# A change to a kernel

A Trainium2 kernel in raw Bass. Each change is traced through the code before it is run; then its result is given, and at the end why.

## The inputs

From the reference program:

~~~python
D_MODEL = 1024
BATCH = 1
SEQ = 512
DEPTH = 1
EXPAND = 2
D_MIX = EXPAND * D_MODEL
HEAD_DIM = 64
D_SSM = D_MIX // 2
D_ATT = D_MIX - D_SSM
H_SSM = D_SSM // HEAD_DIM
H_ATT = D_ATT // HEAD_DIM
SSM_GROUPS = 2
SSM_HPG = H_SSM // SSM_GROUPS
D_STATE = 128
CONV_K = 4
CONV_DIM = D_SSM + 2 * SSM_GROUPS * D_STATE
SSD_CHUNK = 128
DT_MIN = 0.001
DT_MAX = 0.1
ATT_BLOCK = 128
N_EXPERT_GROUPS = 4
EXPERTS_PER_GROUP = 8
N_EXPERTS = N_EXPERT_GROUPS * EXPERTS_PER_GROUP
D_EXPERT = D_MODEL // 4
TOP_K_IN_GROUP = 2
EPS = 1e-6
OFF_Z = 0
OFF_XBC = OFF_Z + D_SSM
OFF_DT = OFF_XBC + CONV_DIM
OFF_Q = OFF_DT + H_SSM
OFF_K = OFF_Q + D_ATT
OFF_V = OFF_K + D_ATT
OFF_F = OFF_V + D_ATT
IN_COLS = OFF_F + H_ATT
kernel_name = "hybrid_ssd_fox_hmoe"
_drawn_inputs = setup_inputs
def setup_inputs(seed: int = 0) -> dict:
    key = jax.random.key(seed)
    ks = jax.random.split(key, 24)
    f32 = jnp.float32
    nrm = lambda k, shp, sc: (jax.random.normal(k, shp, f32) * sc).astype(f32)
    gain = lambda k, shp: 1.0 + 0.05 * jax.random.normal(k, shp, f32)
    dt0 = jnp.exp(jax.random.uniform(ks[5], (DEPTH, H_SSM), f32, np.log(DT_MIN), np.log(DT_MAX)))
    return {
        "x": jax.random.normal(ks[0], (BATCH, SEQ, D_MODEL), f32),
        "norm_mix_w": gain(ks[1], (DEPTH, D_MODEL)),
        "w_in": nrm(ks[2], (DEPTH, D_MODEL, IN_COLS), D_MODEL ** -0.5),
        "conv_w": nrm(ks[3], (DEPTH, CONV_K, CONV_DIM), CONV_K ** -0.5),
        "conv_b": nrm(ks[4], (DEPTH, CONV_DIM), 0.01),
        "dt_bias": dt0 + jnp.log(-jnp.expm1(-dt0)),
        "a_log": jnp.log(jax.random.uniform(ks[6], (DEPTH, H_SSM), f32, 1.0, 16.0)),
        "d_skip": gain(ks[7], (DEPTH, H_SSM)),
        "ssm_norm_w": gain(ks[8], (DEPTH, D_SSM)),
        "q_norm_w": gain(ks[9], (DEPTH, HEAD_DIM)),
        "k_norm_w": gain(ks[10], (DEPTH, HEAD_DIM)),
        "fox_f_bias": 3.0 + 0.5 * jax.random.normal(ks[11], (DEPTH, H_ATT), f32),
        "att_out_norm_w": gain(ks[12], (DEPTH, D_ATT)),
        "w_out": nrm(ks[13], (DEPTH, D_MIX, D_MODEL), D_MIX ** -0.5),
        "norm_ffn_w": gain(ks[14], (DEPTH, D_MODEL)),
        "w_router_group": nrm(ks[15], (DEPTH, D_MODEL, N_EXPERT_GROUPS), D_MODEL ** -0.5),
        "b_router_group": nrm(ks[16], (DEPTH, N_EXPERT_GROUPS), 0.01),
        "w_router_expert": nrm(ks[17], (DEPTH, D_MODEL, N_EXPERTS), D_MODEL ** -0.5),
        "b_router_expert": nrm(ks[18], (DEPTH, N_EXPERTS), 0.01),
        "w_expert_gate": nrm(ks[19], (DEPTH, N_EXPERTS, D_MODEL, D_EXPERT), D_MODEL ** -0.5),
        "w_expert_up": nrm(ks[20], (DEPTH, N_EXPERTS, D_MODEL, D_EXPERT), D_MODEL ** -0.5),
        "w_expert_down": nrm(ks[21], (DEPTH, N_EXPERTS, D_EXPERT, D_MODEL), D_EXPERT ** -0.5),
    }
def setup_inputs(seed=0):
    import zlib
    import numpy as np
    out = dict(_drawn_inputs(seed))
    spreads = {}
    factors = {'conv_b': 4.764, 'b_router_group': 7.827, 'b_router_expert': 6.448}
    for name, (base, spread) in spreads.items():
        noise = np.random.default_rng([zlib.crc32(name.encode()), seed]).standard_normal(out[name].shape)
        drawn = base * np.exp(spread * noise) if base else spread * noise
        out[name] = __import__('jax').numpy.asarray(drawn.astype(out[name].dtype))
    for name, factor in factors.items():
        out[name] = (out[name] * factor).astype(out[name].dtype)
    return out
~~~

## The kernel

This version passes the check below. Parts that the changes do not touch are left out, as marked.

~~~python
from contextlib import ExitStack
import concourse.bass as bass
from concourse import mybir
ALU = mybir.AluOpType
ACT = mybir.ActivationFunctionType
AX = mybir.AxisListType.X
F32 = mybir.dt.float32
F32R = mybir.dt.float32r
BF16 = mybir.dt.bfloat16
I32 = mybir.dt.int32
P = 128
D = 1024
T = 512
TC = T // P
KC = D // P
H = 16
HD = 64
DS = 1024
CONV_K = 4
OFF_Z, OFF_XBC = 0, DS
OFF_DT = OFF_XBC + DS + 512
OFF_Q = OFF_DT + H
OFF_K = OFF_Q + DS
OFF_V = OFF_K + DS
OFF_F = OFF_V + DS
NG, NEG = 4, 8
NE = NG * NEG
DE = 256
EPS = 1e-6
MASKED = -1e30
CAP = 64
NPAIR = NE // 2
ROUNDS = T // CAP
NGU, NDN = 3, 4
NO_ROW = 4 * T
BLK = 512
RAW = 6
HL = 10
BLOCKS = ([("xbc", 2), ("xbc", 0), ("xbc", 1), ("z", 0), ("z", 1), ("q", 0), ("q", 1), ("k", 0), ("k", 1),
           ("v", 0), ("v", 1), ("so", 0), ("so", 1), ("ao", 0), ("ao", 1)])
NSLOT = len(BLOCKS) * KC
N_XBC, N_Z, N_QK, N_V, N_SO, N_AO, N_END = 0, 12, 20, 36, 44, 52, 60
SSD_OUT = {3: (0, 1, 2), 4: (3, 4, 5), 5: (6, 7)}
FEAT = [8, 9, 10, 11, 0, 1, 2, 3, 4, 5, 6, 7]
TRANSPOSED = [n for n in range(12) if FEAT[n] < 10]
T_X, T_QK, T_SY, T_P, T_AY, T_XN, T_END = 8, 18, 34, 42, 106, 114, 122
NU = TC * H
CV_MIX, CV_SSM, CV_ATT, CV_TAP, CV_CB, CV_Q, CV_K, CV_N = 0, 8, 16, 24, 72, 84, 85, 86
def hybrid_layer(nc, x, norm_mix_w, w_in, conv_w, conv_b, dt_bias, a_log, d_skip, ssm_norm_w, q_norm_w, k_norm_w,
# ... lines 50 to 52 left out
    xn_dram = nc.dram_tensor("xn_rows", [T, D], F32).ap()
    slots_dram = nc.dram_tensor("slots", [T * NE, 4], I32).ap()
    slots_by_pos = slots_dram.rearrange("(s e) w -> s (e w)", e=NE)
    with ExitStack() as ctx:
        uid = [0]
        def sb(name, shape, dt=F32, where=ctx):
            return where.enter_context(nc.sbuf_tensor("s_" + name, shape, dt))
        def overlay(name, kbytes, *groups):
            got = {}
            for group in groups:
                with ExitStack() as inner:
                    for n, shape, dt in group:
                        got[n] = sb(n, shape, dt, inner)
            sb(name, [P, kbytes * 256])
            return got
        sems = {}
        def sem(name):
            if name not in sems:
                sems[name] = ctx.enter_context(nc.semaphore(name))
            return sems[name]
# ... lines 73 to 108 left out
        crow = sb("crow", [96, T], BF16)
        cvec = sb("cvec", [P, CV_N])
        qkw = sb("qkw", [P, 1])
        eps = sb("eps", [P, 1])
        brow = sb("brow", [P, 32])
        alog, dskip = sb("alog", [P, H]), sb("dskip", [P, H])
        rbias = sb("rbias", [P, NG + NE])
        sp, lf, cum, tot = (sb(n, [P, TC, 32]) for n in ("sp", "lf", "cum", "tot"))
        ncum, ecum, dte, etot = (sb(n, [P, TC, H]) for n in ("ncum", "ecum", "dte", "etot"))
        ea = sb("ea", [P, H])
        ssq, rln, rx = (sb(n, [P, 4]) for n in ("ssq", "rln", "rx"))
        yss, yln, rs_s = (sb(n, [P, 4]) for n in ("yss", "yln", "rs_s"))
        ass, aln, rs_a = (sb(n, [P, 4]) for n in ("ass", "aln", "rs_a"))
        fss, fln, rf = (sb(n, [P, 4]) for n in ("fss", "fln", "rf"))
        qss, qr = (sb(n, [P, 16, 8]) for n in ("qss", "qr"))
        nmax, rsum, rinv = (sb(n, [P, NU]) for n in ("nmax", "rsum", "rinv"))
        iota = sb("iota", [P, NE])
        tok = sb("tok", [P, TC])
        lgT, wr = m["lgT"], m["wr"]
        per_token = sb("per_token", [P, 11, TC])
        inv, gi, gm, zg, pg, m1, i1, m2, i2, e2, e21 = (per_token[:, i, :] for i in range(11))
        goh, gex = sb("goh", [P, TC, NG]), sb("gex", [P, TC, NG])
        eid = sb("eid", [P, 2, TC])
        place = sb("place", [P, 2, TC])
        dest_i = sb("dest_i", [P, 2, TC], I32)
        pay = sb("pay", [P, 2, TC, 4], I32)
        most = sb("most", [P, 1])
        most_i = sb("most_i", [P, 1], I32)
        slots = m["slots"]
        slot = m["slot"]
        spare = sb("spare", [1, 1])
        ps = [ctx.enter_context(nc.psum_tensor(f"bank{i}", [P, 512], F32)) for i in range(8)]
        raw, wh, wl = m["raw"], m["wh"], m["wl"]
        xin, hTf, hTh, hTl = m["xin"], m["hTf"], m["hTh"], m["hTl"]
        qT, kT, X, ya = m["qT"], m["kT"], m["X"], m["ya"]
        Btm, BC, up, acc, xs = m["Btm"], m["BC"], m["up"], m["acc"], m["xs"]
        dec, M, Xs, Hst, y, yo, cbs = (m[n] for n in ("dec", "M", "Xs", "Hst", "y", "yo", "cbs"))
        Pe, PT, yTf = m["Pe"], m["PT"], m["yTf"]
        V = X
        wdtf, cb3, vecs, u, ab, ew, w1, rw, cor, res = (
            m[n] for n in ("wdtf", "cb3", "vecs", "u", "ab", "ew", "w1", "rw", "cor", "res"))
        lg, gsel, sel, sel2, oh, t8 = (m[n] for n in ("lg", "gsel", "sel", "sel2", "oh", "t8"))
        E12, t12, occ, xn = (m[n] for n in ("E12", "t12", "occ", "xn"))
        def heads(ap, n=HD):
            return ap.rearrange("p (h d) -> p h d", d=n)
        def over(ap, *shape):
            return ap.unsqueeze(len(ap.shape)).broadcast_to(list(shape))
        def slot_source(i):
            kind, j = BLOCKS[i // KC]
            k = i % KC
            if kind in ("so", "ao"):
                r = (DS if kind == "ao" else 0) + k * P
                return w_out[r:r + P, j * BLK:(j + 1) * BLK]
            c = {"xbc": OFF_XBC, "z": OFF_Z, "q": OFF_Q, "k": OFF_K, "v": OFF_V}[kind] + j * BLK
            return w_in[k * P:(k + 1) * P, c:c + BLK]
        def pass_read(eng, n):
            if n < N_Z:
                eng.wait_ge(sem("up_copied"), n + 1)
            elif n < N_QK:
                eng.wait_ge(sem("z_silu"), n - N_Z + 1)
            elif n < N_V:
                eng.wait_ge(sem("qk_scaled"), n - N_QK + 1)
            elif n < N_SO:
                eng.wait_ge(sem("v_copied"), n - N_V + 1)
            else:
                eng.wait_ge(sem("residual_added"), n - N_SO + 1)
        def slot_read(eng, i):
            b, k = divmod(i, KC)
            if k < KC - 1:
                eng.wait_ge(sem("slot_used"), b * (KC - 1) + k + 1)
            else:
                eng.wait_ge(sem("pass_done"), 4 * b + 4)
        def low_made(eng, what, i):
            eng.wait_ge(sem(f"{what}_low_{'dve' if i % 2 else 'pool'}"), i // 2 + 1)
        def low_part(eng, what, i, low, full, high):
            eng.wait_ge(sem(what + "_high"), i + 1)
            eng.tensor_tensor(low, full, high.bitcast(F32), ALU.subtract)\
                .then_inc(sem(f"{what}_low_{'dve' if i % 2 else 'pool'}"), 1)
        def weight_low(eng, i):
            low_part(eng, "w", i, wl[:, i % HL, :], raw[:, i % RAW, :], wh[:, i % HL, :])
        def input_low(eng, k):
            low_part(eng, "hT", k, hTl[:, k, :], hTf[:, k, :], hTh[:, k, :])
        def output_low(eng, k, group):
            hi, lo = ((m["syTh"], m["syTl"]), (m["ayTh"], m["ayTl"]))[group]
            low_part(eng, "yT", group * KC + k, lo[:, k, :], yTf[:, k % 2, :], hi[:, k, :])
        def slots_after(n):
            b, j = divmod(n, 4)
            first = b * KC + HL
            took = range(first, first + KC - 1) if j == 2 else range(first + KC - 1, first + KC) if j == 3 else ()
            return [i for i in took if i < NSLOT]
        def t_read(eng, i):
            if i < T_X:
                eng.wait_ge(sem("hT_scaled"), i + 1)
            elif i < T_QK:
                eng.wait_ge(sem("x_rows"), i - T_X + 1)
            elif i < T_SY:
                eng.wait_ge(sem("qkT_stored"), i - T_QK + 1)
            elif i < T_P:
                eng.wait_ge(sem("yT_scaled"), i - T_SY + 1)
            elif i < T_AY:
                pt_stored(eng, i - T_P)
            elif i < T_XN:
                eng.wait_ge(sem("yT_scaled"), KC + i - T_AY + 1)
            else:
                xnT_stored(eng, i - T_XN)
        def xnT_stored(eng, k):
            eng.wait_ge(sem("xnT_stored_act" if k % 2 == 0 else "xnT_stored_dve"), k // 2 + 1)
        def pt_stored(eng, v):
            eng.wait_ge(sem("pt_stored_act" if v % 2 == 0 else "pt_stored_dve"), v // 2 + 1)
        def tbank(i):
            return ps[2 + i % 2]
        def load_weight_slot(sp, i):
            if i >= RAW:
                low_made(sp, "w", i - RAW)
            sp.dma_start(raw[:, i % RAW, :], slot_source(i)).then_inc(sem(f"raw_in{i % RAW}"), 16)
        def gate_up_in(eng, p, r4):
            if isinstance(p, int):
                eng.wait_ge(sem(f"gu_in{p % NGU}"), 64 * (p // NGU + 1))
                return m[f"gu{p % NGU}"]
            b = r4 % 2
            eng.wait_ge(sem(f"gu_in{b}"), (p - b) * 32 + 64 * (len(range(b, NPAIR, NGU)) + 1 - NPAIR // 2))
            return m[f"gu{b}"]
        def down_in(eng, p, r4):
            if isinstance(p, int):
                eng.wait_ge(sem(f"dn_in{p % NDN}"), 32 * (p // NDN + 1))
                return m[f"dn{p % NDN}"]
            b = r4 % 2
            eng.wait_ge(sem(f"dn_in{b}"), (p - b) * 16 + 32 * (len(range(b, NPAIR, NDN)) + 1 - NPAIR // 2))
            return m[f"dn{b}"]
        def load_gate_up(sp, p, b, wrap=False, parts=(0, 1, 2, 3)):
            e = p % NPAIR if wrap else p
            for half in range(2):
                for which, w in ((0, w_expert_gate), (1, w_expert_up)):
                    if 2 * half + which not in parts:
                        continue
                    src = w[0][bass.ds(e + half * NPAIR, 1)].rearrange("e (p k) f -> p (e k f)", p=P)
                    sp.dma_start(m[f"gu{b}"][:, half, which, :, :].rearrange("p k f -> p (k f)"), src).then_inc(sem(f"gu_in{b}"), 16)
        def load_down(sp, p, b, wrap=False):
            e = p % NPAIR if wrap else p
            for half in range(2):
                src = w_expert_down[0][bass.ds(e + half * NPAIR, 1)].rearrange("e (p k) n -> p (e k n)", p=P)
                sp.dma_start(m[f"dn{b}"][:, half, :, :].rearrange("p k n -> p (k n)"), src).then_inc(sem(f"dn_in{b}"), 16)
        def more_experts(eng, expert):
            eng.wait_ge(sem("most_known"), 1)
            over_cap = eng.value_load(most_i[0:1, 0:1])
            with eng.If(over_cap > CAP):
                with eng.Fori(NPAIR // 4, ROUNDS * NPAIR // 4) as it:
                    for r in range(4):
                        expert(it * 4 + r, r)
        block = ctx.enter_context(nc.Block())
        @block.sync
        def _(sp):
            for c in range(TC):
                sp.dma_start(xin[:, c, :], x[c * P:(c + 1) * P, :]).then_inc(sem(f"x_in{c}"), 16)
            sp.dma_start(vecs[CV_MIX:CV_MIX + 8, :], norm_mix_w[0].rearrange("(k p) -> k p", p=P)).then_inc(sem("vec_in"), 16)
            sp.dma_start(vecs[CV_SSM:CV_SSM + 8, :], ssm_norm_w[0].rearrange("(k p) -> k p", p=P)).then_inc(sem("vec_in"), 16)
            sp.dma_start(vecs[CV_ATT:CV_ATT + 8, :], att_out_norm_w[0].rearrange("(k p) -> k p", p=P)).then_inc(sem("vec_in"), 16)
            sp.dma_start(vecs[CV_TAP:CV_TAP + 48, :], conv_w[0].rearrange("j (f p) -> (j f) p", p=P)).then_inc(sem("vec_in"), 16)
            sp.dma_start(vecs[CV_CB:CV_CB + 12, :], conv_b[0].rearrange("(f p) -> f p", p=P)).then_inc(sem("vec_in"), 16)
            for r, w in ((CV_Q, q_norm_w), (CV_K, k_norm_w)):
                for half in range(2):
                    sp.dma_start(vecs[r:r + 1, half * HD:(half + 1) * HD], w[0:1, :]).then_inc(sem("vec_in"), 16)
            for k, (c0) in enumerate((OFF_DT, OFF_F)):
                sp.dma_start(wdtf[:, :, k * H:(k + 1) * H],
                             w_in[:, c0:c0 + H].rearrange("(k p) c -> p k c", p=P)).then_inc(sem("wdtf_in"), 16)
            for i in range((N_SO // 4 + 1) * KC):
                load_weight_slot(sp, i)
            sp.wait_ge(sem("sy_transposed"), KC)
            sp.wait_ge(sem("y_squared"), TC)
            sp.dma_start(zs[:, :, :], x.rearrange("(c p) d -> p c d", p=P)).then_inc(sem("residual_in"), 16)
            for i in range((N_SO // 4 + 1) * KC, NSLOT):
                load_weight_slot(sp, i)
            sp.wait_ge(sem("pass_done"), N_AO)
            load_gate_up(sp, 0, 0)
            load_down(sp, 0, 0)
            sp.wait_ge(sem("pv_done"), NU)
            load_down(sp, 2, 2)
            sp.wait_ge(sem("pass_done"), N_AO + 4)
            for i in range(NSLOT - RAW, NSLOT):
                low_made(sp, "w", i)
            load_down(sp, 1, 1)
            sp.wait_ge(sem("pass_done"), N_END)
            load_gate_up(sp, 1, 1)
            for c in range(TC):
                sp.wait_ge(sem("residual_added"), 12 + c + 1)
                sp.dma_start(out[c * P:(c + 1) * P, :], zs[:, c, :]).then_inc(sem("out_stored"), 16)
            sp.wait_ge(sem("xn_transposed"), KC)
            sp.wait_ge(sem("xn_out"), 16 * TC)
            load_gate_up(sp, 2, 2, parts=(0, 1, 2))
            sp.wait_ge(sem("xg_in0"), 16)
            load_gate_up(sp, 2, 2, parts=(3,))
            sp.wait_ge(sem("out_stored"), 16 * TC)
            sp.wait_ge(sem("xn_scaled"), TC)
            load_down(sp, 3, 3)
            sp.wait_ge(sem("gate_up_done"), 1)
            load_gate_up(sp, 3, 0)
            for p in range(4, NPAIR + 1):
                if p > 4:
                    sp.wait_ge(sem("down_done"), p - NDN)
                    load_down(sp, p - 1, (p - 1) % NDN)
                if p < NPAIR:
                    sp.wait_ge(sem("gate_up_done"), p - NGU + 1)
                    load_gate_up(sp, p, p % NGU)
            sp.wait_ge(sem("most_known"), 1)
            over_cap = sp.value_load(most_i[0:1, 0:1])
            with sp.If(over_cap > CAP):
                with sp.Fori(NPAIR // 2, ROUNDS * NPAIR // 2) as it:
                    for b in range(2):
                        sp.wait_ge(sem("gate_up_done"), it * 2 + (b - 1))
                        load_gate_up(sp, it * 2 + b, b, True)
                        sp.wait_ge(sem("down_done"), it * 2 + (b - 1))
                        load_down(sp, it * 2 + b, b, True)
                for j in range(2):
                    sp.wait_ge(sem(f"rows_out{j}"), 16 * (ROUNDS * NPAIR // 2))
            sp.wait_ge(sem("out_stored"), 16 * TC)
            for j in range(2):
                sp.wait_ge(sem(f"rows_out{j}"), 16 * (NPAIR // 2))
        @block.gpsimd
        def _(pool):
            count = [0]
            def step():
                count[0] += 1
                return count[0]
            pool.memset(ones[:], 1.0).then_inc(sem("const_ones"), 1)
            pool.memset(ident[:], 0.0).then_inc(sem("pool_seq"), 1)
            pool.wait_ge(sem("pool_seq"), step())
            pool.affine_select(out=ident[:], in_=ident[:], compare_op=ALU.not_equal, fill=1.0, base=0,
                               pattern=[[-1, P]], channel_multiplier=1).then_inc(sem("const_ident"), 1)
            pool.wait_ge(sem("const_ident"), 1)
            pool.wait_ge(sem("const_ones"), 1)
            pool.affine_select(out=tri[:], in_=ones[:], compare_op=ALU.is_ge, fill=0.0, base=0,
                               pattern=[[1, P]], channel_multiplier=-1).then_inc(sem("const_tri"), 1)
            pool.affine_select(out=stri[:], in_=ones[:], compare_op=ALU.is_gt, fill=0.0, base=0,
                               pattern=[[1, P]], channel_multiplier=-1).then_inc(sem("const_tri"), 1)
            pool.tensor_copy(ident_b[:], ident[:]).then_inc(sem("pool_seq"), 1)
            pool.wait_ge(sem("pool_seq"), step())
            pool.memset(mask_ssd[:], 0.0).then_inc(sem("pool_seq"), 1)
            pool.wait_ge(sem("pool_seq"), step())
            pool.memset(mask_att[:], 0.0).then_inc(sem("pool_seq"), 1)
            pool.wait_ge(sem("pool_seq"), step())
            pool.affine_select(out=mask_ssd[:], in_=mask_ssd[:], compare_op=ALU.is_ge, fill=MASKED, base=0,
                               pattern=[[1, P]], channel_multiplier=-1).then_inc(sem("pool_seq"), 1)
            pool.wait_ge(sem("pool_seq"), step())
            pool.affine_select(out=mask_att[:], in_=mask_att[:], compare_op=ALU.is_ge, fill=MASKED, base=0,
                               pattern=[[-1, P]], channel_multiplier=1).then_inc(sem("pool_seq"), 1)
            pool.wait_ge(sem("pool_seq"), step())
            pool.memset(hsel[:], 0.0).then_inc(sem("pool_seq"), 1)
            pool.wait_ge(sem("pool_seq"), step())
            for part in range(3):
                last = pool.affine_select(out=hsel[:], in_=hsel[:], compare_op=ALU.not_equal, fill=1.0, base=-32 * part,
                                          pattern=[[-1, 32]], channel_multiplier=1)
                if part < 2:
                    last.then_inc(sem("pool_seq"), 1)
                    pool.wait_ge(sem("pool_seq"), step())
            last.then_inc(sem("const_masks"), 1)
            pool.iota(iota[:], [[1, NE]], base=0, channel_multiplier=0, allow_small_or_imprecise_dtypes=True)\
                .then_inc(sem("pool_seq"), 1)
            pool.wait_ge(sem("pool_seq"), step())
            pool.iota(tok[:], [[P, TC]], base=0, channel_multiplier=1, allow_small_or_imprecise_dtypes=True)\
                .then_inc(sem("pool_seq"), 1)
            pool.wait_ge(sem("pool_seq"), step())
            for field in (0, 1, 3):
                for k in range(2):
                    pool.tensor_copy(pay[:, k, :, field], tok[:]).then_inc(sem("tokens_known" if field == 3 and k else "pool_seq"), 1)
                    if field < 3 or k == 0:
                        pool.wait_ge(sem("pool_seq"), step())
            init = m["slot_init"]
            pool.memset(init[:], 0).then_inc(sem("pool_seq"), 1)
            pool.wait_ge(sem("pool_seq"), step())
            pool.memset(init[:].rearrange("p (s w) -> p s w", w=4)[:, :, 0:2], NO_ROW).then_inc(sem("pool_seq"), 1)
            pool.wait_ge(sem("pool_seq"), step())
            pool.dma_start(slots_dram.rearrange("(p s) w -> p (s w)", p=P), init[:]).then_inc(sem("slots_cleared"), 16)
            def lows(first, end):
                for i in range(first, end, 2):
                    weight_low(pool, i)
            for k in range(0, KC, 2):
                input_low(pool, k)
            def scaled_x(c):
                if c < TC - 1:
                    if c:
                        pool.wait_ge(sem("state_done"), 2 * c)
                    pool.tensor_tensor(heads(Xs[:]), heads(X[:, c, :]), over(dte[:, c, :], P, H, HD), ALU.mult)\
                        .then_inc(sem("x_to_end"), 1)
                if c:
                    pool.wait_ge(sem("gated"), c)
                pool.tensor_tensor(heads(y[:]), heads(X[:, c, :]), over(dskip[:], P, H, HD), ALU.mult)\
                    .then_inc(sem("y_skip"), 1)
            def gate(c):
                pool.wait_ge(sem("y_whole"), 2 * c + 2)
                pool.wait_ge(sem("z_silu"), TC + c + 1)
                pool.tensor_tensor(zs[:, c, :], y[:], zs[:, c, :], ALU.mult).then_inc(sem("gated"), 1)
            lows(0, KC * 5)
            pool.wait_ge(sem("scales_known"), 1)
            pool.wait_ge(sem("x_rows"), 10)
            pool.wait_ge(sem("dskip_in"), 16)
            scaled_x(0)
            lows(KC * 5, KC * 6)
            for c in range(TC - 1):
                gate(c)
                lows(KC * (6 + c), KC * (7 + c))
                scaled_x(c + 1)
            lows(KC * 9, KC * 10)
            gate(TC - 1)
            lows(KC * 10, KC * 10 + HL)
            for k in range(0, KC, 2):
                output_low(pool, k, 0)
            lows(KC * 10 + HL, KC * 13 + HL)
            for k in range(0, KC, 2):
                output_low(pool, k, 1)
            lows(KC * 13 + HL, NSLOT)
            pool.wait_ge(sem("slots_cleared"), 16)
            pool.wait_ge(sem("payload_ready"), 1)
            for k in range(2):
                for c in range(TC):
                    pool.indirect_dma_start(
                        out=slots_dram[:, :], out_offset=bass.IndirectOffsetOnAxis(ap=dest_i[:, k, c:c + 1], axis=0),
                        in_=pay[:, k, c, :], in_offset=None).then_inc(sem("slots_moved"), 16)
            pool.wait_ge(sem("slots_moved"), 16 * (2 * TC))
            pool.wait_ge(sem("xn_out"), 16 * TC)
            def held(n):
                pool.wait_ge(sem("pool_seq"), n + count[0])
                pool.tensor_tensor(spare[0:1, 0:1], ones[0:1, 0:1], ones[0:1, 0:1], ALU.mult).then_inc(sem("pool_seq"), 1)
            def gather(p):
                j = p % 2
                if p >= 2:
                    pool.wait_ge(sem("xg_transposed"), p - 1)
                pool.indirect_dma_start(out=m["xg"][:, j, :], out_offset=None, in_=xn_dram[:, :],
                                        in_offset=bass.IndirectOffsetOnAxis(ap=slots[:, p, 0:1], axis=0),
                                        bounds_check=T - 1, oob_is_err=False).then_inc(sem(f"xg_in{j}"), 16)
            def scatter(p):
                j = p % 2
                if p:
                    pool.wait_ge(sem(f"rows_out{1 - j}"), (p + j) * 8)
                pool.wait_ge(sem("y_scaled_act"), p + 1)
                pool.wait_ge(sem("y_scaled_dve"), p + 1)
                pool.indirect_dma_start(out=out[:, :], out_offset=bass.IndirectOffsetOnAxis(ap=slots[:, p, 1:2], axis=0),
                                        in_=m["yrow"][:, j, :], in_offset=None, bounds_check=T - 1, oob_is_err=False,
                                        compute_op=ALU.add).then_inc(sem(f"rows_out{j}"), 16)
            def gather_more(p, r4, n, row):
                j, e = r4 % 2, p % NPAIR
                pool.wait_ge(sem("xg_transposed"), p - 1)
                pool.wait_ge(sem(f"rows_out{j}"), (p - j) * 8)
                pool.wait_ge(sem("y_scaled_act"), p - 1)
                pool.wait_ge(sem("y_scaled_dve"), p - 1)
                held(n)
                for half in range(2):
                    pool.dma_start(slot[half * CAP:(half + 1) * CAP, r4, :],
                                   slots_by_pos[bass.ds(row, CAP), bass.ds((e + half * NPAIR) * 4, 4)])\
                        .then_inc(sem(f"slot_in{j}"), 16)
                pool.wait_ge(sem(f"slot_in{j}"), (p - j) * 16 - NPAIR * 16 + 32)
                held(n + 1)
                pool.indirect_dma_start(out=m["xg"][:, j, :], out_offset=None, in_=xn_dram[:, :],
                                        in_offset=bass.IndirectOffsetOnAxis(ap=slot[:, r4, 0:1], axis=0),
                                        bounds_check=T - 1, oob_is_err=False)\
                    .then_inc(sem(f"xg_in{j}"), 16)
            def scatter_more(p, r4, n):
                j = r4 % 2
                pool.wait_ge(sem(f"rows_out{1 - j}"), (p + j) * 8)
                pool.wait_ge(sem("y_scaled_act"), p + 1)
                pool.wait_ge(sem("y_scaled_dve"), p + 1)
                held(n)
                pool.indirect_dma_start(out=out[:, :], out_offset=bass.IndirectOffsetOnAxis(ap=slot[:, r4, 1:2], axis=0),
                                        in_=m["yrow"][:, j, :], in_offset=None, bounds_check=T - 1, oob_is_err=False,
                                        compute_op=ALU.add).then_inc(sem(f"rows_out{j}"), 16)
            pool.wait_ge(sem("most_known"), 1)
            for half in range(2):
                pool.dma_start(slots[half * CAP:(half + 1) * CAP, :, :].rearrange("p e w -> p (e w)"),
                               slots_by_pos[0:CAP, half * NPAIR * 4:(half + 1) * NPAIR * 4]).then_inc(sem("slots_moved"), 16)
            pool.wait_ge(sem("slots_moved"), 16 * (2 * TC + 2))
            gather(0)
            gather(1)
            pool.wait_ge(sem("out_stored"), 16 * TC)
            gather(2)
            gather(3)
            for p in range(NPAIR):
                if p + 4 < NPAIR:
                    gather(p + 4)
                scatter(p)
            pool.wait_ge(sem("most_known"), 1)
            over_cap = pool.value_load(most_i[0:1, 0:1])
            with pool.If(over_cap > CAP):
                with pool.Fori(NPAIR // 4, ROUNDS * NPAIR // 4) as it:
                    for r4 in (0, 2):
                        for j in range(2):
                            gather_more(it * 4 + (r4 + j), r4 + j, it * 12 + (3 * r4 + 2 * j - 3 * NPAIR), (it // (NPAIR // 4)) * CAP)
                        for j in range(2):
                            scatter_more(it * 4 + (r4 + j), r4 + j, it * 12 + (3 * r4 + 4 + j - 3 * NPAIR))
                for j in range(2):
                    pool.wait_ge(sem(f"rows_out{j}"), 16 * (ROUNDS * NPAIR // 2))
        @block.scalar
        def _(act):
            def rstd(total, ln, r, name, scale, width):
                act.activation(ln, total, ACT.Ln, bias=eps[:], scale=1.0 / width).then_inc(sem(name + "_ln"), 1)
                act.wait_ge(sem(name + "_ln"), scale)
                act.activation(r, ln, ACT.Exp, scale=-0.5).then_inc(sem(name + "_rstd"), 1)
            act.preload_act_table_set("natural_log_exp_and_others")
            act.wait_ge(sem("eps_set"), 1)
            for c in range(TC):
                act.wait_ge(sem(f"x_in{c}"), 16)
                if c:
                    act.wait_ge(sem("x_squared"), c)
                act.activation(hTf[:, 0:2, :].rearrange("p k t -> p (k t)"), xin[:, c, :], ACT.Square, accum_out=ssq[:, c:c + 1])\
                    .then_inc(sem("x_squared"), 1)
            act.wait_ge(sem("x_squared"), TC)
            rstd(ssq[:], rln[:], rx[:], "x", 1, D)
            act.dma_start(brow[:, 0:H], dt_bias[0].partition_broadcast(P)).then_inc(sem("brow_in"), 16)
            act.dma_start(brow[:, H:], fox_f_bias[0].partition_broadcast(P)).then_inc(sem("brow_in"), 16)
            act.dma_start(alog[:], a_log[0].partition_broadcast(P)).then_inc(sem("alog_in"), 16)
            act.dma_start(dskip[:], d_skip[0].partition_broadcast(P)).then_inc(sem("dskip_in"), 16)
            act.dma_start(rbias[:, 0:NG], b_router_group[0].partition_broadcast(P)).then_inc(sem("rbias_in"), 16)
            act.dma_start(rbias[:, NG:], b_router_expert[0].partition_broadcast(P)).then_inc(sem("rbias_in"), 16)
            for k in range(KC):
                act.wait_ge(sem("hT_scaled"), k + 1)
                act.activation(hTh[:, k, :], hTf[:, k, :], ACT.Copy).then_inc(sem("hT_high"), 1)
            def high(i):
                act.wait_ge(sem(f"raw_in{i % RAW}"), 16 * (i // RAW + 1))
                if i >= HL:
                    slot_read(act, i - HL)
                act.activation(wh[:, i % HL, :], raw[:, i % RAW, :], ACT.Copy).then_inc(sem("w_high"), 1)
            for i in range(HL):
                high(i)
            act.wait_ge(sem("dt_abs"), 1)
            act.activation(ew[:], ab[:], ACT.Exp, scale=-1.0).then_inc(sem("dt_exp"), 1)
            act.wait_ge(sem("alog_in"), 16)
            act.activation(ea[:], alog[:], ACT.Exp).then_inc(sem("a_exp"), 1)
            act.wait_ge(sem("dt_one_plus"), 1)
            act.activation(ab[:], w1[:], ACT.Ln).then_inc(sem("dt_ln"), 1)
            def highs_after(n):
                for i in slots_after(n):
                    high(i)
            def silu_x(n):
                act.wait_ge(sem("conv_done"), n + 1)
                f = FEAT[n]
                if f < 8:
                    if n >= 6:
                        act.wait_ge(sem("x_transposed"), n - 2 - 1)
                    dst = xs[:, n % 2, :]
                else:
                    dst = BC[:, f - 8, :]
                act.activation(dst, acc[:, n % 2, :], ACT.Silu).then_inc(sem("x_silu"), 1)
            for n in range(N_XBC, N_Z):
                act.wait_ge(sem("pass_done"), n + 1)
                if n >= 2:
                    act.wait_ge(sem("conv_done"), n - 1)
                act.activation(up[:, n % 2, 3:], ps[n % 2][:], ACT.Copy).then_inc(sem("up_copied"), 1)
                if n:
                    silu_x(n - 1)
                highs_after(n)
            silu_x(N_Z - 1)
            act.wait_ge(sem("ends_known"), 1)
            act.activation(ecum[:], cum[:, :, 0:H], ACT.Exp).then_inc(sem("decays_exp"), 1)
            act.activation(dte[:], res[:, :, 0:H], ACT.Exp).then_inc(sem("decays_exp"), 1)
            act.activation(etot[:], tot[:, :, 0:H], ACT.Exp).then_inc(sem("decays_exp"), 1)
            for n in range(N_Z, N_QK):
                i = n - N_Z
                act.wait_ge(sem("pass_done"), n + 1)
                act.activation(zs[:, n % 4, (i // 4) * BLK:(i // 4 + 1) * BLK], ps[n % 2][:], ACT.Silu)\
                    .then_inc(sem("z_silu"), 1)
                highs_after(n)
            def qk_square(i):
                act.wait_ge(sem("pass_done"), N_QK + i + 1)
                if i:
                    act.wait_ge(sem("qk_sum"), i)
                act.activation(m["sq"][:], ps[i % 2][:], ACT.Square).then_inc(sem("qk_squared"), 1)
            def qk_rstd(i):
                act.wait_ge(sem("qk_sum"), i + 1)
                rstd(qss[:, i, :], qss[:, i, :], qr[:, i, :], "qk", i + 1, HD)
            def qk_store(i):
                act.wait_ge(sem("qk_transposed"), i + 1)
                b, c = (i // 4) % 2, i % 4
                dst = (qT if i < 8 else kT)[:, 4 * b:4 * b + 4, c * P:(c + 1) * P]
                src = tbank(T_QK + i)[:].rearrange("p (r t) -> p r t", r=4)
                act.activation(dst, src, ACT.Copy, scale=qkw[:] if i < 8 else 1.0).then_inc(sem("qkT_stored"), 1)
            def decays(c, w):
                act.wait_ge(sem("seg_done"), 4 * c + w + 1)
                if 4 * c + w >= 2:
                    act.wait_ge(sem("m_done"), 4 * c + w - 1)
                for h in range(4 * w, 4 * w + 4):
                    q = (h % 4) * P
                    last = act.activation(dec[:, w % 2, q:q + P], ps[5 + w % 2][:, q:q + P], ACT.Exp, bias=ncum[:, c, h:h + 1])
                last.then_inc(sem("decay_exp"), 1)
            def cb_copy(c):
                act.wait_ge(sem("cb_done"), c + 1)
                if c:
                    act.wait_ge(sem("m_done"), 4 * c)
                act.activation(cbs[:], ps[4][:, 0:256], ACT.Copy).then_inc(sem("cb_copied"), 1)
            def y_square(c):
                act.wait_ge(sem("gated"), c + 1)
                act.activation(Pe[:, 0:2, :].rearrange("p a t -> p (a t)"), zs[:, c, :], ACT.Square, accum_out=yss[:, c:c + 1]).then_inc(sem("y_squared"), 1)
                act.wait_ge(sem("y_squared"), c + 1)
            act.preload_act_table_set("natural_log_exp_and_others")
            for i in range(16):
                n = N_QK + i
                qk_square(i)
                qk_rstd(i)
                if i:
                    qk_store(i - 1)
                if i % 4 == 0:
                    cb_copy(i // 4)
                    decays(i // 4, 0)
                    decays(i // 4, 1)
                if i % 4 == 1:
                    decays(i // 4, 2)
                    decays(i // 4, 3)
                highs_after(n)
            qk_store(15)
            def y_high(k, group):
                act.wait_ge(sem("yT_scaled"), group * KC + k + 1)
                if k == 0:
                    act.wait_ge(sem("gated"), TC)
                    if group:
                        act.wait_ge(sem("pass_done"), N_AO)
                hi = (m["syTh"], m["ayTh"])[group]
                act.activation(hi[:, k, :], yTf[:, k % 2, :], ACT.Copy).then_inc(sem("yT_high"), 1)
            for i in range(8):
                n = N_V + i
                act.wait_ge(sem("pass_done"), n + 1)
                if i == 0:
                    act.wait_ge(sem("diag_done"), 4 * TC)
                    act.wait_ge(sem("y_skip"), TC)
                act.activation(V[:, i % 4, (i // 4) * BLK:(i // 4 + 1) * BLK], ps[n % 2][:], ACT.Copy).then_inc(sem("v_copied"), 1)
                highs_after(n)
                for k in SSD_OUT.get(i, ()):
                    y_high(k, 0)
                if i == 5:
                    for c in range(TC):
# ... lines 635 to 639 left out
            def p_exp(v):
                n = P * (v // H + 1)
                act.wait_ge(sem("max_known"), v + 1)
                if v >= 3:
                    act.wait_ge(sem("p_transposed"), v - 2)
                act.activation(Pe[:, v % 3, 0:n], ps[4 + v % 3][:, 0:n], ACT.Exp, bias=nmax[:, v:v + 1],
                               accum_out=rsum[:, v:v + 1]).then_inc(sem("p_exp"), 1)
            def pt_store(v):
                n = P * (v // H + 1)
                act.wait_ge(sem("p_transposed"), v + 1)
                if v >= 2:
                    act.wait_ge(sem("pv_done"), v - 1)
                act.activation(PT[:, v % 2, 0:n], tbank(T_P + v)[:, 0:n], ACT.Copy).then_inc(sem("pt_stored_act"), 1)
# ... lines 653 to 698 left out
            def tokens_copy(p, j):
                act.wait_ge(sem("xg_transposed"), p + 1)
                if not isinstance(p, int) or p >= 2:
                    act.wait_ge(sem("gate_up_done"), p - 1)
                act.activation(m["xgT"][:, j, 0:4, :].rearrange("p k t -> p (k t)"), ps[2][:], ACT.Copy).then_inc(sem("xgT_act"), 1)
            def gate(p, j):
                act.wait_ge(sem("gate_up_done"), p + 1)
                if not isinstance(p, int) or p >= 1:
                    act.wait_ge(sem("hid_done"), p)
                act.activation(m["sg"][:], ps[j][:, 0:DE], ACT.Silu).then_inc(sem("gate_silu"), 1)
            def rows_scale(p, j, gates):
                act.wait_ge(sem("down_done"), p + 1)
                if not isinstance(p, int) or p >= 2:
                    act.wait_ge(sem(f"rows_out{j}"), (p - j) * 8)
                act.activation(m["yrow"][:, j, 0:BLK], ps[6][:], ACT.Copy, scale=gates.bitcast(F32)).then_inc(sem("y_scaled_act"), 1)
            def expert_more(p, r4):
                tokens_copy(p, r4 % 2)
                gate(p, r4 % 2)
                rows_scale(p, r4 % 2, slot[:, r4, 2:3])
# ... lines 718 to 728 left out
        def _(pe):
# ... lines 730 to 746 left out
            def three(dst, ah, al, bh, bl, start, stop):
                pe.matmul(dst, ah, bh, start=start, stop=False)
                pe.matmul(dst, ah, bl, start=False, stop=False)
                return pe.matmul(dst, al, bh, start=False, stop=stop)
# ... lines 751 to 778 left out
            def x_transpose(q):
                n = TRANSPOSED[q]
                f = FEAT[n]
                pe.wait_ge(sem("x_silu"), n + 1)
                t_read(pe, T_X + q - 2)
                src = xs[:, n % 2, :] if f < 8 else BC[:, f - 8, :]
                for c in range(TC):
                    last = pe.transpose(tbank(T_X + q)[:, c * P:(c + 1) * P], src[:, c * P:(c + 1) * P], ident[:])
                last.then_inc(sem("x_transposed"), 1)
            def small_sums():
                pe.wait_ge(sem("dtf_copied"), 2)
                for c in range(TC):
                    at = slice(c // 2 * HD, c // 2 * HD + 32)
                    last = pe.transpose(ps[6 + c // 2][:, c % 2 * 32:(c % 2 + 1) * 32], m["dtfT"][at, c % 2 * P:(c % 2 + 1) * P],
                                        ident[at, at])
                last.then_inc(sem("dtf_rows"), 1)
            def small_cums():
                pe.wait_ge(sem("logs_known"), 1)
                pe.wait_ge(sem("const_tri"), 2)
                pe.wait_ge(sem("const_ones"), 1)
                flat = lf[:].rearrange("p c h -> p (c h)")
                pe.matmul(ps[7][:, 0:P], tri[:], flat, start=True, stop=True)
                pe.matmul(ps[7][:, P:2 * P], ones[:], flat, start=True, stop=True).then_inc(sem("cums_done"), 1)
            def small_rows():
                pe.wait_ge(sem("parts_known"), 1)
                pe.wait_ge(sem("const_masks"), 1)
                for c in range(TC):
                    last = pe.transpose(ps[5][0:96, :].bitcast(BF16)[:, c * P:(c + 1) * P], cb3[:, c, :], ident_b[:])
                last.then_inc(sem("crow_done"), 1)
# ... lines 808 to 819 left out
            def seg(c, w):
                v = 4 * c + w
                if v >= 2:
                    pe.wait_ge(sem("decay_exp"), v - 1)
                for h in range(4 * w, 4 * w + 4):
                    dst = ps[5 + w % 2][:, (h % 4) * P:(h % 4 + 1) * P]
                    pe.matmul(dst, hsel[:, h:h + 1].broadcast_to([96, P]), crow[:, c * P:(c + 1) * P], start=True, stop=False)
                    last = pe.matmul(dst, ident_b[:], mask_ssd[:], start=False, stop=True)
                last.then_inc(sem("seg_done"), 1)
# ... lines 829 to 842 left out
            def cb(c):
                if c:
                    pe.wait_ge(sem("state_kept"), 2 * c - 1)
                for g in range(2):
                    last = pe.matmul(ps[4][:, g * P:(g + 1) * P], BC[:, g, c * P:(c + 1) * P], BC[:, 2 + g, c * P:(c + 1) * P],
                                     start=True, stop=True)
                last.then_inc(sem("cb_done"), 1)
            def y_off(c, g):
                if g == 0:
                    pe.wait_ge(sem("cb_copied"), c + 1)
                else:
                    pe.wait_ge(sem("y_off_scaled"), 2 * (c - 1) + 1)
                pe.wait_ge(sem("state_kept"), 2 * (c - 1) + g + 1)
                pe.matmul(ps[4][:], BC[:, 2 + g, c * P:(c + 1) * P], Hst[:, g * BLK:(g + 1) * BLK], start=True, stop=True)\
                    .then_inc(sem("y_off_done"), 1)
# ... lines 858 to 868 left out
            def qk_transpose(i):
                pe.wait_ge(sem("qk_scaled"), i + 1)
                t_read(pe, T_QK + i - 2)
                for r in range(4):
                    last = pe.transpose(tbank(T_QK + i)[:, r * P:(r + 1) * P], m["qn"][:, i % 2, r * P:(r + 1) * P], ident[:])
                last.then_inc(sem("qk_transposed"), 1)
# ... lines 875 to 907 left out
            def y_transpose(k, group):
                i = (T_SY, T_AY)[group] + k
                t_read(pe, i - 2)
                src = (zs, ya)[group]
                for c in range(TC):
                    if group == 0:
                        pe.wait_ge(sem("gated"), c + 1)
                    last = pe.transpose(tbank(i)[:, c * P:(c + 1) * P], src[:, c, k * P:(k + 1) * P], ident[:])
                last.then_inc(sem("sy_transposed" if group == 0 else "ay_transposed"), 1)
# ... lines 917 to 933 left out
            def p_transpose(v):
                pe.wait_ge(sem("p_exp"), v + 1)
                t_read(pe, T_P + v - 2)
                for kb in range(v // H + 1):
                    last = pe.transpose(tbank(T_P + v)[:, kb * P:(kb + 1) * P], Pe[:, v % 3, kb * P:(kb + 1) * P], ident[:])
                last.then_inc(sem("p_transposed"), 1)
# ... lines 940 to 968 left out
            def router(k):
                xnT_stored(pe, k)
                for half in range(2):
                    last = pe.matmul(ps[4][half * HD:half * HD + NG + NE, 0:T // 2], wr[:, k, :],
                                     m["xnT"][:, k, half * T // 2:(half + 1) * T // 2], start=(k == 0), stop=(k == KC - 1))
                return last
# ... lines 975 to 1000 left out
            def tokens_transpose(p, j):
                pe.wait_ge(sem(f"xg_in{j}"), (p - j) * 8 + 16)
                if not isinstance(p, int) or p >= 1:
                    pe.wait_ge(sem("xgT_act"), p)
                    pe.wait_ge(sem("xgT_dve"), p)
                rows = m["xg"][:, j, :].rearrange("t (p k) -> t k p", k=KC)
                for k in range(KC):
                    last = pe.transpose(ps[2 + k // 4][:, (k % 4) * P:(k % 4 + 1) * P], rows[:, k, :], ident[:])
                last.then_inc(sem("xg_transposed"), 1)
            def gate_up(p, r4):
# ... lines 1011 to 1016 left out
                for k in range(KC):
                    for half in range(2):
                        r = slice(half * CAP, (half + 1) * CAP)
                        last = pe.matmul(ps[j][r, :].rearrange("p (w f) -> p w f", w=2), m["xgT"][:, j, k, r],
                                         gu[:, half, :, k, :], start=(k == 0), stop=(k == KC - 1))
                last.then_inc(sem("gate_up_done"), 1)
            def hid_transpose(p):
                pe.wait_ge(sem("hid_done"), p + 1)
                if not isinstance(p, int) or p >= 1:
                    pe.wait_ge(sem("hidT_stored"), p)
                for q in range(2):
                    last = pe.transpose(ps[4][:, q * P:(q + 1) * P], m["hid"][:].rearrange("t (p q) -> t q p", q=2)[:, q, :], ident[:])
                last.then_inc(sem("hid_transposed"), 1)
            def down(p, r4):
# ... lines 1031 to 1036 left out
                for nb in range(2):
                    for q in range(2):
                        for half in range(2):
                            r = slice(half * CAP, (half + 1) * CAP)
                            at = q * P + half * CAP
                            last = pe.matmul(ps[6 + nb][r, :], m["hidT"][:, j, at:at + CAP], dn[:, half, q, nb * BLK:(nb + 1) * BLK],
                                             start=(q == 0), stop=(q == 1))
                last.then_inc(sem("down_done"), 1)
            def expert_more(p, r4):
                tokens_transpose(p, r4 % 2)
                gate_up(p, r4)
                hid_transpose(p)
                down(p, r4)
# ... lines 1050 to 1061 left out
        def _(dve):
            count = [0]
            def step():
                count[0] += 1
                return count[0]
# ... lines 1067 to 1151 left out
            def lows_after(n):
                for i in slots_after(n):
                    if i % 2:
                        weight_low(dve, i)
            def crow_copy():
                dve.wait_ge(sem("crow_done"), 1)
                dve.tensor_copy(crow[:], ps[5][0:96, :].bitcast(BF16)[:, 0:T]).then_inc(sem("crow_copied"), 1)
# ... lines 1159 to 1174 left out
            def x_rows(q):
                dve.wait_ge(sem("x_transposed"), q + 1)
                f = FEAT[TRANSPOSED[q]]
                dst = X[:, :, f * P:(f + 1) * P] if f < 8 else Btm[:, :, (f - 8) * P:(f - 7) * P]
                dve.tensor_copy(dst, tbank(T_X + q)[:].rearrange("p (c t) -> p c t", c=TC)).then_inc(sem("x_rows"), 1)
# ... lines 1180 to 1193 left out
            def qk_sum(i):
                dve.wait_ge(sem("qk_squared"), i + 1)
                dve.tensor_reduce(qss[:, i, :], heads(m["sq"][:]), AX, ALU.add).then_inc(sem("qk_sum"), 1)
            def qk_scale(i):
                dve.wait_ge(sem("qk_rstd"), i + 1)
                if i >= 2:
                    dve.wait_ge(sem("qk_transposed"), i - 1)
                dve.tensor_tensor(heads(m["qn"][:, i % 2, :]), heads(ps[i % 2][:]), over(qr[:, i, :], P, 8, HD), ALU.mult)\
                    .then_inc(sem("qk_scaled"), 1)
# ... lines 1203 to 1259 left out
            def yT_scale(k, group):
                dve.wait_ge(sem("sy_transposed" if group == 0 else "ay_transposed"), k + 1)
                if k >= 2:
                    low_made(dve, "yT", group * KC + k - 2)
                col = (CV_SSM, CV_ATT)[group] + k
                dve.tensor_scalar(yTf[:, k % 2, :], tbank((T_SY, T_AY)[group] + k)[:], cvec[:, col:col + 1], None, ALU.mult)\
                    .then_inc(sem("yT_scaled"), 1)
# ... lines 1267 to 1274 left out
            def add_residual(i):
                n = N_SO + i
                dve.wait_ge(sem("pass_done"), n + 1)
                r = rs_s if i < 8 else rs_a
                dst = zs[:, i % 4, (i // 4 % 2) * BLK:(i // 4 % 2 + 1) * BLK]
                dve.scalar_tensor_tensor(out=dst, in0=ps[n % 2][:], scalar=r[:, i % 4:i % 4 + 1], in1=dst, op0=ALU.mult, op1=ALU.add)\
                    .then_inc(sem("residual_added"), 1)
                lows_after(n)
# ... lines 1283 to 1286 left out
            def row_max(v):
                n = P * (v // H + 1)
                dve.wait_ge(sem("s_done"), v + 1)
                dve.tensor_reduce(nmax[:, v:v + 1], ps[4 + v % 3][:, 0:n], AX, ALU.max, negate=True).then_inc(sem("max_known"), 1)
            def pt_store(v):
                n = P * (v // H + 1)
                dve.wait_ge(sem("p_transposed"), v + 1)
                if v >= 2:
                    dve.wait_ge(sem("pv_done"), v - 1)
                dve.tensor_copy(PT[:, v % 2, 0:n], tbank(T_P + v)[:, 0:n]).then_inc(sem("pt_stored_dve"), 1)
            def ya_store(w):
                qb, g = divmod(w, 2)
                dve.wait_ge(sem("pv_done"), 8 * w + 8)
                dve.reciprocal(rinv[:, 8 * w:8 * w + 8], rsum[:, 8 * w:8 * w + 8]).then_inc(sem("dve_seq"), 1)
                dve.wait_ge(sem("dve_seq"), step())
                if w == 0:
                    dve.wait_ge(sem("pass_done"), N_AO)
                dve.tensor_tensor(heads(ya[:, qb, g * BLK:(g + 1) * BLK]), heads(ps[w % 2][:]), over(rinv[:, 8 * w:8 * w + 8], P, 8, HD),
                                  ALU.mult).then_inc(sem("ya_stored"), 1)
# ... lines 1306 to 1349 left out
            def one_hot(dst, at, n):
                dve.tensor_tensor(dst, iota[:, 0:n].unsqueeze(1).broadcast_to([P, TC, n]), over(at, P, TC, n), ALU.is_equal)\
                    .then_inc(sem("dve_seq"), 1)
                dve.wait_ge(sem("dve_seq"), step())
# ... lines 1354 to 1408 left out
            def tokens_copy(p, j):
                dve.wait_ge(sem("xg_transposed"), p + 1)
                if not isinstance(p, int) or p >= 2:
                    dve.wait_ge(sem("gate_up_done"), p - 1)
                dve.tensor_copy(m["xgT"][:, j, 4:8, :].rearrange("p k t -> p (k t)"), ps[3][:]).then_inc(sem("xgT_dve"), 1)
            def gated(p, j):
                dve.wait_ge(sem("gate_silu"), p + 1)
                if not isinstance(p, int) or p >= 1:
                    dve.wait_ge(sem("hid_transposed"), p)
                dve.tensor_tensor(m["hid"][:], m["sg"][:], ps[j][:, DE:], ALU.mult).then_inc(sem("hid_done"), 1)
            def hidT_store(p, j):
                dve.wait_ge(sem("hid_transposed"), p + 1)
                if not isinstance(p, int) or p >= 2:
                    dve.wait_ge(sem("down_done"), p - 1)
                dve.tensor_copy(m["hidT"][:, j, :], ps[4][:, 0:DE]).then_inc(sem("hidT_stored"), 1)
            def rows_scale(p, j, gates):
                dve.wait_ge(sem("down_done"), p + 1)
                if not isinstance(p, int) or p >= 2:
                    dve.wait_ge(sem(f"rows_out{j}"), (p - j) * 8)
                dve.tensor_scalar(m["yrow"][:, j, BLK:], ps[7][:], gates.bitcast(F32), None, ALU.mult).then_inc(sem("y_scaled_dve"), 1)
            def expert_more(p, r4):
                tokens_copy(p, r4 % 2)
                gated(p, r4 % 2)
                hidT_store(p, r4 % 2)
                rows_scale(p, r4 % 2, slot[:, r4, 2:3])
# ... lines 1434 to 1444 left out
_INS = ["x", "norm_mix_w", "w_in", "conv_w", "conv_b", "dt_bias", "a_log", "d_skip", "ssm_norm_w", "q_norm_w", "k_norm_w",
        "fox_f_bias", "att_out_norm_w", "w_out", "norm_ffn_w", "w_router_group", "b_router_group", "w_router_expert",
        "b_router_expert", "w_expert_gate", "w_expert_up", "w_expert_down"]
def kernel(**inputs):
# ... lines 1449 to 1454 left out
    for name in _INS:
        a = _np.ascontiguousarray(inputs[name])
        arrays[f"in_{name}_dram"] = a
        args.append(nc.dram_tensor(f"in_{name}_dram", a.shape, _mybir.dt.from_np(a.dtype), kind="ExternalInput").ap())
    args.append(nc.dram_tensor("out_0_dram", (1, T, D), _mybir.dt.float32, kind="ExternalOutput").ap())
# ... lines 1460 to 1463 left out
~~~

## The check

Each version is built for the chip and then run in the instruction-level simulator with its race detector on. The run must end, and the outputs must be finite and agree with the reference within bounds. A version can fail by a data race, a semaphore race, a deadlock, NaN or inf, wrong values, a read of memory that it has not written, or a refusal by the build. The simulator fills memory that was never written with NaN and refuses most reads of bytes that still belong to an earlier tile.

## Change 1, to the kernel above

~~~diff
--- before.py
+++ after.py
@@ -251,7 +251,7 @@
         def more_experts(eng, expert):
             eng.wait_ge(sem("most_known"), 1)
             over_cap = eng.value_load(most_i[0:1, 0:1])
-            with eng.If(over_cap > CAP):
+            with eng.If(over_cap > 0):
                 with eng.Fori(NPAIR // 4, ROUNDS * NPAIR // 4) as it:
                     for r in range(4):
                         expert(it * 4 + r, r)
@@ -311,7 +311,9 @@
                     load_gate_up(sp, p, p % NGU)
             sp.wait_ge(sem("most_known"), 1)
             over_cap = sp.value_load(most_i[0:1, 0:1])
-            with sp.If(over_cap > CAP):
+            with sp.If(over_cap > 0):
+                sp.wait_ge(sem("gate_up_done"), NPAIR)
+                sp.wait_ge(sem("down_done"), NPAIR)
                 with sp.Fori(NPAIR // 2, ROUNDS * NPAIR // 2) as it:
                     for b in range(2):
                         sp.wait_ge(sem("gate_up_done"), it * 2 + (b - 1))
@@ -486,7 +488,7 @@
                 scatter(p)
             pool.wait_ge(sem("most_known"), 1)
             over_cap = pool.value_load(most_i[0:1, 0:1])
-            with pool.If(over_cap > CAP):
+            with pool.If(over_cap > 0):
                 with pool.Fori(NPAIR // 4, ROUNDS * NPAIR // 4) as it:
                     for r4 in (0, 2):
                         for j in range(2):
~~~

### Trace

1. The diff in order.
   - `more_experts`: `over_cap > CAP` becomes `over_cap > 0`, for every engine that calls it with `expert_more`.
   - sync: the same test, plus two waits before its loop, `gate_up_done >= 16` and `down_done >= 16`; buffers `gu0`, `gu1`, `dn0`, `dn1`.
   - gpsimd: the same test; `slot`, `xg`, `yrow`, `slot_in`, `xg_in`, `rows_out`, `pool_seq`.

2. Do all engines agree on the branch? Each reads `most_i[0:1, 0:1]` after `most_known`, and all three printed tests change together. By its name and its comparison with CAP, `most_i` is the largest expert load, so it is positive with 512 tokens. The loops cover p = 16 to 127: `Fori(4, 32)` by four, or `Fori(8, 64)` by two on sync. They agree.

3. Do the extra rounds change values? Round `it // 4` is 1 to 7, so `row` runs from 64 to 448, and 448 + 64 = 512 fits `slots_by_pos`. Unfilled records hold NO_ROW = 2048 in words 0 and 1 and zero in the gate. With `bounds_check=T - 1, oob_is_err=False`, empty records gather and scatter nothing. Records above CAP, if any, are added by their owner round. The values hold. Skipped `xg` rows keep what the main pairs left there.

4. Weight slots on entry: p=16 loads `gu0`. Pair 15 used 15 % 3 = 0, also `gu0`. The loop wait at it=8, b=0 is only 15, which does not cover pair 15. The added `gate_up_done >= 16` does. `gu1` was last used by pair 13, `dn0` by 12 and `dn1` by 13; `down_done >= 16` covers both. Later, p=18 waits for 17, so pair 16 has left `gu0`; p=127 waits for 126, so pair 125 has left `gu1`.

5. Can the added waits block? Pairs 0 to 15 have every load issued before the If, including `load_down(15)`, emitted at p=16 of the Python loop. PE needs nothing from sync's If to finish those pairs. No cycle.

6. Weight arrival counts. `gu_in0` has six main loads, 384; p=16 asks 512 + 64(6+1-8) = 448, the seventh. `gu_in1` has 320; p=17 asks 512 - 128 = 384. `dn_in0` has 128; p=16 asks 256 - 96 = 160. `dn_in1` gives the same 160. Each further trip adds 64 or 32, matching the steps of the formulas. Every wait asks for the full total, as the Trainium skill's DMA page requires, and reuse waits for PE.

7. Gather on gpsimd. At p=16: `xg_transposed >= 15` frees `xg[0]` from pair 14; `rows_out0 >= 128` means eight even scatters; `slot_in0` asks 256 - 256 + 32 = 32, both halves. At p=18 it asks 64, at p=126 it asks 1792 = 56 × 32. `xg_in0` at p=16 asks 144, nine gathers. Exact.

8. Is `slot[:, r4, :]` overwritten while pair p-4 still uses it? `rows_out{j} >= (p-j)*8` includes scatter p-2 and hence p-4; both `y_scaled` waits at p-1 cover the gate reads. The half copies write partitions 0 to 63 and 64 to 127, so all offsets are written first. Closed.

9. `held` counts: trip it=4 uses 0,1,2,3,4,5 for r4=0 and 6,7,8,9,10,11 for r4=2; it=5 begins at 12. Every earlier `pool_seq` increment has a `step`, so the base equals `count[0]`. Writes to `spare` stay ordered.

10. Scatter order. p=16 asks `rows_out1 >= 128`, scatter 15; p=17 asks `rows_out0 >= 144`, scatter 16. Accumulates on `out` therefore never overlap, which the DMA page demands. The final 1024 is 64 scatters per parity.

11. Could gpsimd stall the ring? It issues gathers 16 and 17, then waits for pair 16's `y_scaled`. PE has tokens and weights, so it proceeds. Gather 18 needs `rows_out0 >= 144`, already waited for. No cycle.

12. Compute banks: `tokens_transpose` waits `xgT_act` and `xgT_dve` at p; `hid_transpose` waits `hidT_stored`; sequential PE order holds `ps[j]` until `hid_done`. Some waits in `gate_up` and `down` are left out, as is the layout of `m["slot"]`; nothing printed contradicts them.

13. The riskiest new access is sync's write of `gu0` for pair 16 against pair 15's matmuls; `sp.wait_ge(sem("gate_up_done"), NPAIR)` closes it. The residue is unseen lines and the length of seven mostly empty rounds. The forecast is a pass with unchanged values.

Verdict before the run: it passes the check (chance of passing: 77 in 100).

### Result

The version passed the check.

## Why change 1 passed

A near version failed with a data race:

~~~text
RaceCondition: Single-core race (core 0)
WRITE(s_gu0) without proper synchronization with prior op WRITE(s_gu0) that updates gu_in0 to 336, but this WRITE only waited on gu_in0 >= 320. Both are SDMA packets (numbered per (queue, engine) ring, over the whole run, in the order their producers registered them): prior is packets on HWDGE queue of SP (qSPDynamicHW) engines 0,1,2,3,4,5,6,7,8,9,10,11,12,13,14,15 (#230 on engine 0); current is packets on HWDGE queue of SP (qSPDynamicHW) engines 0,1,2,3,4,5,6,7,8,9,10,11,12,13,14,15 (#236 on engine 0): same ring (engine 0), but no packet from #230 up to (not including) #236 carries DMB or WB, [cut]
[cut]
~~~

From that version to this one:

~~~diff
--- before.py
+++ after.py
@@ -313,4 +313,6 @@
             over_cap = sp.value_load(most_i[0:1, 0:1])
             with sp.If(over_cap > 0):
+                sp.wait_ge(sem("gate_up_done"), NPAIR)
+                sp.wait_ge(sem("down_done"), NPAIR)
                 with sp.Fori(NPAIR // 2, ROUNDS * NPAIR // 2) as it:
                     for b in range(2):
~~~

The place that could break is sync's first load of the extra rounds. Pair 16 writes `gu0`, which pair 15 filled last (15 % 3 = 0). The loop's first wait, `it * 2 + (b - 1)`, is 15, so it covers pairs 0 to 14 only. Among those, PE's last wait on `gu_in0` was for pair 12: 64 * 5 = 320.

The near version, without the added hunk, failed exactly there. The message has prior WRITE `s_gu0` raising `gu_in0` to 336 = 320 + 16, the first of pair 15's four copies. The current write had waited only on 320. The packet numbers likely fit: four `gu0` copies and two of `load_down(15)` lead from #230 to #236.

`sp.wait_ge(sem("gate_up_done"), NPAIR)` closes it. Sixteen increments mean PE passed pair 15, whose wait was `gu_in0 >= 384`. The deciding rule comes from the message, and the Trainium skill's DMA page agrees: two DMA writes of the same bytes on one engine and queue are not ordered by that queue, only a completion semaphore orders them.

The kernel before the change has the same weak loop wait. Its guard `over_cap > CAP` likely kept the loop from running; the value of `most_i` is not printed. The added `down_done` wait is not needed for `dn0` and `dn1`, since the loop's own 15 already covers pairs 12 and 13. Pair 15's down product depends on its `gate_up`, so that wait may order the `gu0` copies as well; the two lines were added together, and the run does not separate them.

On a chip. No chip run of this version is shown, and a pass in the simulator leaves that open.

The trace in hindsight. The forecast was right. Step 4 decided it: it found that 15 "does not cover pair 15" and that the added wait of 16 does. Step 4 speaks of pair 15's use of `gu0` and step 13 of its matmuls; the near run reported its incoming copies instead, a write against a write, and the same line orders both. Step 2 took the meaning of `most_i` from its name, and step 12 rested on left-out lines of `gate_up` and `down` and the layout of `m["slot"]`; the pass settles those doubts for the simulator only.

To carry over. When a guard is loosened so that a loop with its own two-buffer rotation follows a loop with three buffers, recount the first trips' waits against the last user of each buffer, its incoming DMA included. A wait that is one short leaves a write against a write.
